# A change to a kernel

A Trainium2 kernel in raw Bass. Each change is traced through the code before it is run; then its result is given, and at the end why.

## The inputs

From the reference program:

~~~python
D_MODEL = 1024
BATCH = 1
SEQ = 256
DEPTH = 2
GRID_W = 64
CTX_LEN = 256
HEAD_DIM = 64
EPS = 1e-6
NEG = -1e30
FOURIER_WIDTH = D_MODEL // 2
FOURIER_GROUPS = 4
FOURIER_GROUP_CH = FOURIER_WIDTH // FOURIER_GROUPS
WIN_Q_HEADS = (D_MODEL // 2) // HEAD_DIM
WIN_KV_HEADS = 2
WIN_RADIUS = 128
WIN_BLOCK = 128
EV_IN_WIDTH = FOURIER_WIDTH + (WIN_Q_HEADS + 2 * WIN_KV_HEADS) * HEAD_DIM
EV_OUT_WIDTH = FOURIER_WIDTH + WIN_Q_HEADS * HEAD_DIM
NA_HEADS = D_MODEL // HEAD_DIM
NA_KH = 8
NA_KW = 16
ROPE_THETA = 10000.0
ROPE_FREQS = HEAD_DIM // 4
D_FF = ((8 * D_MODEL // 3 + 255) // 256) * 256
N_EVEN = (DEPTH + 1) // 2
N_ODD = DEPTH // 2
DEPTH_2 = 1
N_META = 16
D_HY = 512
HY_GROUPS = 8
HY_SHORT = 3
HY_EMB = 33
HY_BANDS = (HY_EMB - 1) // 2
HY_FFN = 64
HY_TARGET = 1e-2
HY_DECAY_HI = 0.3
HY_DECAY_LO = 1.5
D_RG = 1024
RG_HEADS = 8
RG_HEAD_DIM = D_RG // RG_HEADS
RG_CONV = 4
RG_C = 8.0
PEER_HEADS = 8
N_KEYS = 128
N_EXPERTS = N_KEYS * N_KEYS
D_KEY = 256
def setup_inputs(seed=0):
    out = dict(first_inputs(seed))
    for name, value in second_inputs(seed + 1).items():
        if name != "x":
            out[name + "_2"] = value
    return out
def setup_inputs(seed=0):
    import zlib
    import numpy as np
    out = dict(_drawn_inputs(seed))
    spreads = {}
    factors = {'norm1_g': 5.924,
     'norm2_g': 3.662,
     'ev_q_norm': 8.0,
     'ev_k_norm': 8.0,
     'ev_sink': 8.0,
     'od_q_norm': 8.0,
     'od_k_norm': 8.0,
     'od_rel_bias': 8.0,
     'g_final_2': 24.985,
     'b_gate_2': 54.832,
     'hy_freq_2': 37.477,
     'rg_gate_b_2': 200.0,
     'g_ffn_2': 200.0,
     'meta_2': 8.0,
     'g_mix_2': 8.0,
     'hy_conv_b_2': 8.0,
     'hy_w1_2': 2.699,
     'hy_b1_2': 2.699,
     'hy_w2_2': 2.814,
     'hy_b2_2': 3.702,
     'hy_w3_2': 2.704,
     'hy_b3_2': 3.581,
     'rg_conv_b_2': 64.0,
     'rg_gate_w_2': 18.192,
     'rg_lambda_2': 60.672}
    for name, (base, spread) in spreads.items():
        noise = np.random.default_rng([zlib.crc32(name.encode()), seed]).standard_normal(out[name].shape)
        drawn = base * np.exp(spread * noise) if base else spread * noise
        out[name] = __import__('jax').numpy.asarray(drawn.astype(out[name].dtype))
    for name, factor in factors.items():
        out[name] = (out[name] * factor).astype(out[name].dtype)
    return out
~~~

## The kernel

This version passes the check below. Parts that the changes do not touch are left out, as marked.

~~~python
from contextlib import ExitStack
import numpy as np
import concourse.bass as bass
from concourse import mybir
F32 = mybir.dt.float32
F32R = mybir.dt.float32r
U32 = mybir.dt.uint32
ALU = mybir.AluOpType
ACT = mybir.ActivationFunctionType
AX = mybir.AxisListType.X
P = 128
D = 1024
DC = D // P
L = 256
C = 256
T = L + C
# ... lines 17 to 23 left out
LT = META + L
# ... lines 25 to 31 left out
KEYS = 128
PH = 8
TOPK = 16
RING = 6
PARTS = 3
# ... lines 37 to 42 stand in the diff
          ("hy_out", 4), ("w_out2", 8), ("wq", 16), ("peer", 2 * KEYS)]
SLOT = {}
_at = 0
for _n, _c in STREAM:
    SLOT[_n] = _at
    _at += _c
NSLOTS = _at
SPLIT = ("ev_in", "ffn_gu0", "ffn_d0", "od_in", "ffn_gu1", "ffn_d1", "peer")
ORD = {}
# ... lines 52 to 59 left out
TILES = [("ev_in", 10), ("ev_out", 8), ("ffn_gu0", 2 * FC), ("ffn_d0", 8), ("od_in", 24), ("od_out", 8),
# ... lines 61 to 70 left out
PAR = {}
_at = 0
for _n, _c in PARAMS:
    PAR[_n] = _at
# ... lines 75 to 81 left out
R0 = 26624
SQ10, R10 = 24576, 25600
# ... lines 84 to 117 left out
Y0 = 0
GF0 = 2048
FS0 = 3072
Q0, S0, S20, TS0, TI0, TIF0 = 0, 6144, 10240, 14336, 14848, 15360
CD0, CD20, CS0, CI0 = 15872, 19968, 24064, 24320
# ... lines 123 to 129 stand in the diff
    SM[_n] = _at
    _at += _c
NSM = _at
PAR0 = SMALL0 + NSM
# ... lines 134 to 145 stand in the diff
        ring = ctx.enter_context(nc.sbuf_tensor("weight_ring", [P, RING * 1024], F32))
        with nc.sbuf_tensor("main_zone", [P, TAIL0], F32) as main_zone:
            with nc.sbuf_tensor("tail_zone", [P, SMALL0 - TAIL0], F32) as tail_zone:
                pass
        with nc.sbuf_tensor("residual_place", [P, H0], F32):
            with nc.sbuf_tensor("act_parts", [P, 2 * DC * T], F32R) as act_parts:
                with nc.sbuf_tensor("ffn_hidden_parts", [P, 2 * FC * T], F32R) as ffn_hidden_parts:
                    with nc.sbuf_tensor("first_w_parts", [P, PARTS * 2 * 1024], F32R) as first_w_parts:
                        pass
        ctx.enter_context(nc.sbuf_tensor("gates_place", [P, TAIL0], F32))
        n2_parts = ctx.enter_context(nc.sbuf_tensor("n2_parts", [P, 2 * DC * L], F32R))
        w_parts = ctx.enter_context(nc.sbuf_tensor("w_parts", [P, PARTS * 2 * 1024], F32R))
# ... lines 158 to 160 left out
        fwp = first_w_parts[:, :].rearrange("p (r h n) -> p r h n", r=PARTS, h=2)
        n2p = n2_parts[:, :].rearrange("p (h c n) -> p h c n", h=2, c=DC)
        wp = w_parts[:, :].rearrange("p (r h n) -> p r h n", r=PARTS, h=2)
        ap_ = a_parts[:, :].rearrange("p (r h n) -> p r h n", r=3, h=2)
        bank = [ctx.enter_context(nc.psum_tensor(f"bank{i}", [P, 512], F32)) for i in range(8)]
        def sem(name):
            return ctx.enter_context(nc.semaphore(name))
        def view(at, *dims, parts=P):
            n = int(np.prod(dims))
            if at >= SMALL0:
                v = small_zone[0:parts, at - SMALL0:at - SMALL0 + n]
            elif at >= TAIL0:
                assert at + n <= SMALL0
                v = tail_zone[0:parts, at - TAIL0:at - TAIL0 + n]
            else:
                assert at + n <= TAIL0
                v = main_zone[0:parts, at:at + n]
            if len(dims) == 2:
                return v.rearrange("p (a b) -> p a b", a=dims[0])
            if len(dims) == 3:
                return v.rearrange("p (a b c) -> p a b c", a=dims[0], b=dims[1])
            if len(dims) == 4:
                return v.rearrange("p (a b c d) -> p a b c d", a=dims[0], b=dims[1], c=dims[2])
            return v
        def small(name):
            return view(SMALL0 + SM[name], dict(SMALLS)[name])
        def par(name, i, parts=P):
            return view(PAR0 + PAR[name] + i, 1, parts=parts)
        ident, ones, block64, perm, iota = (small(n) for n in ("ident", "ones", "block", "perm", "iota"))
        landed = [sem(f"weights_landed{r}") for r in range(RING)]
        blocks_used = sem("weight_blocks_used")
        params_in = sem("params_in")
        x_in = sem("x_in")
        even_in = sem("even_tables_in")
        bias_in = sem("bias_in")
        hyena_in = sem("hyena_tables_in")
# ... lines 197 to 202 stand in the diff
        squares_ready = sem("squares_ready")
        sumsq_ready = sem("sumsq_ready")
        var_ready = sem("var_ready")
        std_ready = sem("std_ready")
        scaled_ready = sem("scaled_ready")
# ... lines 208 to 216 left out
        ada_rows = sem("ada_rows_ready")
        ada_rows_copied = sem("ada_rows_copied")
# ... lines 219 to 239 left out
        o_copied = sem("attention_out_copied")
# ... lines 241 to 301 left out
        H = view(H0, DC, T)
        HR = view(HR0, DC, LT)
        N2 = view(N20, DC, L)
        raw = view(P0, DC, T)
        gate_act = view(COS0, 2, T)
        TERMS = ((0, 0), (0, 1), (1, 0))
# ... lines 308 to 314 stand in the diff
            dict(src=X, n=T, out=H, sq=view(SQ0, DC, T), layer=0, which=1),
            dict(src=X, n=T, out=H, sq=view(H0, DC, T), layer=1, which=0),
            dict(src=X[:, :, 0:L], n=L, out=H[:, :, 0:L], sq=view(SQ0, DC, L), layer=1, which=1),
            dict(src=HR, n=LT, out=view(N0, DC, LT), sq=view(SQB0, DC, LT), gain="gmix"),
            dict(src=HR[:, :, META:LT], n=L, out=N2, sq=view(SQB0, DC, L), gain="gffn"),
        ]
        BEFORE = {1: "ev_out", 2: "ffn_d0", 3: "od_out", 5: "w_out2"}
# ... lines 322 to 326 left out
        V = [view(R0, 4, 1, P), view(V10, 4, 8, P)]
# ... lines 328 to 334 left out
        stat = view(ST0, 4, 2 * UNITS)
        QKN = [5, 16]
        CHUNKS = [[(4 + j, T, j // 4, SQ0 + j * T, R0 + j * T) for j in range(5)],
                  [(j, [L, T][j // 8], 2 + j // 8, SQ10 + j % 2 * T, R10 + j % 2 * T) for j in range(16)]]
        def units(l):
            for pair in range(ATT[l]["pairs"]):
                for qt in range(ATT[l]["qt"]):
                    for half in range(2):
                        yield pair, qt, half
# ... lines 344 to 347 left out
        block = ctx.enter_context(nc.Block())
        @block.sync
        def _(sp):
            def load(s):
                sp.dma_start(ring[:, (s % RING) * 1024:(s % RING + 1) * 1024], t["stream"][s, :, :]).then_inc(landed[s % RING], 16)
            for s in range(RING):
                load(s)
            def release(s):
                split, n, name, i = KIND[s - RING]
# ... lines 357 to 363 stand in the diff
            s = RING
            while s < NSLOTS:
                sem_, v = release(s)
                run = 1
                while s + run < NSLOTS and release(s + run) == (sem_, v + run):
# ... lines 369 to 385 left out
        @block.tensor
        def _(pe):
            def weights(s, i=None):
                v = 16 * (s // RING + 1)
                pe.wait_ge(landed[s % RING], v if i is None else i * 16 + v)
                return ring[:, (s % RING) * 1024:(s % RING + 1) * 1024].rearrange("p (k m) -> p k m", k=8)
            def bank_of(n, i=None):
                if n >= LB:
                    pe.wait_ge(tile_free, n - LB + 1 if i is None else i * RING + (n - LB + 1))
                return bank[n % LB]
            def project(name, count, rhs, w, start=0, until=None, normed_by=None):
                s0, n0 = SLOT[name], TILE[name]
                def tile(j, i=None):
                    wb = weights(s0 + j, i)
                    o = bank_of(n0 + j, i)
                    for k in range(DC):
                        if j == 0 and normed_by is not None:
                            pe.wait_ge(normed, DC * normed_by + k + 1)
                        mm = pe.matmul(o[:, 0:w], wb[:, k, :], rhs[:, k, :], start=(k == 0), stop=(k == DC - 1))
                        if k == 0:
                            mm.then_inc(blocks_used, 1)
# ... lines 407 to 421 left out
            def packed(name, tiles, chunks, rhs, w):
                for m in range(tiles):
                    o = bank_of(TILE[name] + m)
                    for k in range(chunks):
                        b = m * chunks + k
                        if b % 8 == 0:
                            wb = weights(SLOT[name] + b // 8)
                        mm = pe.matmul(o[:, 0:w], wb[:, b % 8, :], rhs(m, k), start=(k == 0), stop=(k == chunks - 1))
# ... lines 430 to 446 stand in the diff
                mm = pe.matmul(bank[6][:, 0:d["n"]], ones, d["sq"][:, c, :], start=(c == 0), stop=(c == DC - 1))
                if c == DC - 1:
                    mm.then_inc(sumsq_ready, 1)
# ... lines 450 to 458 stand in the diff
            def fourier():
                pr = projections[0]
                chan = view(DFTE0, 2 * P)
                toks = view(DFTE0 + 256, 2, 2, L)
                pe.wait_ge(even_in, 16 * 4)
                evacuated(pe, "ev_in", 10)
# ... lines 465 to 499 left out
            def rotate(j):
# ... lines 501 to 503 left out
                pe.matmul(bank[2 + j % 2][:, 0:T], perm, projections[0][:, CHUNKS[0][j][0], :],
                          start=True, stop=True).then_inc(rot_ready, 1)
            def v_turn(l, j):
                c0, done = [(9, 0), (16, 1)][l]
                evacuated(pe, ["ev_in", "od_in"][l], c0 + j + 1)
                if done + j >= 2:
                    pe.wait_ge(vt_copied, done + j - 1)
                for kt in range(4):
                    mm = pe.transpose(bank[6 + (done + j) % 2][:, kt * P:(kt + 1) * P],
                                      projections[l][:, c0 + j, kt * P:(kt + 1) * P], ident)
                mm.then_inc(vt_ready, 1)
            def attention(l):
# ... lines 516 to 520 left out
                def scores(i):
                    pair, qt, half = us[i]
                    h = slice(64 * half, 64 * half + 64)
# ... lines 524 to 530 left out
                def turn(i):
# ... lines 532 to 534 left out
                    for kt in range(4):
                        mm = pe.transpose(bank[2 + i % 2][:, kt * P:(kt + 1) * P],
                                          att_e[:, i % 2, kt * P:(kt + 1) * P], ident)
                    mm.then_inc(pt_ready, 1)
                def values(i):
                    pair, qt, half = us[i]
# ... lines 541 to 547 left out
                for i in range(UNITS + 3):
                    if i < UNITS:
                        scores(i)
                        n = len(fill[l])
                        for f in fill[l][i * n // UNITS:(i + 1) * n // UNITS]:
                            ada(*f)
# ... lines 554 to 558 left out
            def split_block(n, i=None):
                pe.wait_ge(w_lo, n + 1 if i is None else i * RING + (n + 1))
                return fwp[:, n % PARTS].rearrange("p h (k m) -> p h k m", k=DC)
            def split_tile(name, j, w, k_norm, i=None):
                wb = split_block(ORD[name] + j, i)
                o = bank_of(TILE[name] + j, i)
                for k in range(DC):
                    if j == 0:
                        pe.wait_ge(normed, DC * k_norm + k + 1)
                    for n, (hw, hx) in enumerate(TERMS):
                        mm = pe.matmul(o[:, 0:w], wb[:, hw, k, :], fin[:, hx, k, 0:w],
# ... lines 570 to 581 left out
            def down(l, w):
                evacuated(pe, f"ffn_gu{l}", 2 * FC)
                name = f"ffn_d{l}"
                for m in range(DC):
                    o = bank_of(TILE[name] + m)
                    for k in range(FC):
                        b = m * FC + k
                        if b % 8 == 0:
                            wb = split_block(ORD[name] + b // 8)
                        for n, (hw, hx) in enumerate(TERMS):
                            mm = pe.matmul(o[:, 0:w], wb[:, hw, b % 8, :], fhid[:, hx, k, 0:w],
                                           start=(k == 0 and n == 0), stop=(k == FC - 1 and n == 2))
                            if b % 8 == 0 and n == 0:
                                mm.then_inc(parts_begun, 1)
                    mm.then_inc(tile_ready, 1)
                    if l == 0 and m >= 1:
                        square_sum(2, m - 1)
                if l == 0:
# ... lines 600 to 620 stand in the diff
                    qk_sum(0, j - 5)
# ... lines 622 to 628 stand in the diff
                split_tile("od_in", j, T, 2)
                if 1 <= j <= 16:
                    qk_sum(1, j - 1)
# ... lines 632 to 638 stand in the diff
            pe.wait_ge(normed, DC * 5)
            n0 = view(N0, DC, LT)
            z = view(FILT0, LT, parts=EMB)
            w1 = view(FILT0 + LT, HF, parts=EMB)
            w2 = view(FILT0 + LT + HF, HF, parts=HF)
            w3 = view(FILT0 + LT + 2 * HF, 2 * HY, parts=HF + 1)
# ... lines 645 to 647 left out
            def rg_gates(d):
                pe.wait_ge(xc_ready, d + 1)
                name = f"rg_gate{d}"
                for m in range(16):
                    o = bank_of(TILE[name] + m)
                    if m % 8 == 0:
                        wb = weights(SLOT[name] + m // 8)
                    xc = view(XC0, RC, LT)[:, m % 8, :]
                    for h in range(2):
                        a, b = h * LT // 2, (h + 1) * LT // 2
                        mm = pe.matmul(o[:, a:b], wb[:, m % 8, :], xc[:, a:b], start=True, stop=True)
                        if h == 0 and m % 8 == 0:
                            mm.then_inc(blocks_used, 1)
# ... lines 661 to 698 left out
            for tt in range(3):
                if tt >= 1:
                    pe.wait_ge(ut_copied, tt)
                for c in range(HC):
                    mm = pe.transpose(bank[6 + tt % 2][0:TTW[tt], c * P:(c + 1) * P],
                                      vx[:, c, tt * P:tt * P + TTW[tt]], ident)
# ... lines 705 to 721 left out
            project_and_sum("w_out2", view(MG0, DC, L), L, 5)
# ... lines 723 to 741 left out
            for n, at in enumerate((E1F0, E2F0, GV0)):
                for tt in range(QT):
                    mm = pe.transpose(bank[4 + n][:, tt * P:(tt + 1) * P], view(at, QT, P)[:, tt, :], ident)
# ... lines 745 to 747 left out
            for n in range(4):
                for j in range(4):
                    c, tt = (n % 2) * 4 + j, n // 2
                    mm = pe.matmul(acc[n][:, j * P:(j + 1) * P], HR[:, c, META + tt * P:META + (tt + 1) * P], ident,
# ... lines 752 to 754 left out
            def gate_tokens(i=None):
                def at(v, per):
                    return v if i is None else i * per + v
                for g in range(4):
                    pe.wait_ge(oh1, at(4 * g + 4, 16))
                    pe.wait_ge(oh2, at(g // 2 + 1, 2))
                    if g % 2:
                        pe.wait_ge(oh2_pool, at(g // 2 + 1, 2))
                    if i is not None:
                        pe.wait_ge(gate_copied, at(g - 3, 4))
# ... lines 765 to 774 left out
            def up(e, b, i=None):
                pe.wait_ge(w_lo, B + b + 1 if i is None else i * RING + (B + b + 1))
                w = wp[:, (B + b) % PARTS].rearrange("p h (k m) -> p h k m", k=DC)
# ... lines 778 to 784 left out
            def spread(e, b, i=None, last=False):
                pe.wait_ge(ea_ready, e + 1 if i is None else i * 3 + (e + 1))
                pe.wait_ge(w_lo, B + b + 1 if i is None else i * RING + (B + b + 1))
                for n in range(4):
                    for m, (ha, hw) in enumerate(TERMS):
                        mm = pe.matmul(acc[n][:, :], ap_[:, e % 3, ha, (n // 2) * P:(n // 2 + 1) * P],
                                       wp[:, (B + b) % PARTS, hw, (n % 2) * 512:(n % 2 + 1) * 512], start=False,
# ... lines 792 to 807 left out
        @block.scalar
        def _(act):
            links = [0]
            def link(ins):
                links[0] += 1
                ins.then_inc(act_chain, 1)
                act.wait_ge(act_chain, links[0])
# ... lines 815 to 820 stand in the diff
                    if k == 0:
                        act.wait_ge(x_in, 32)
                    else:
                        act.wait_ge(x_ready, 1)
# ... lines 825 to 836 stand in the diff
                    return
                for c in range(DC):
                    act.wait_ge(scaled_ready, DC * k + c + 1)
                    for a, b, s in halves(d["n"]):
                        shift = MOD[:, d["layer"], 24 * d["which"] + c, s:s + 1]
# ... lines 842 to 846 left out
            def project_in(l, name, j, first):
                if j == 0:
                    high(name, PARTS - 1)
                b = tile(name, j)
                if first <= j < first + QKN[l]:
                    c, w, g, sq_at, r_at = CHUNKS[l][j - first]
# ... lines 853 to 855 left out
                act.activation(projections[l][:, j, :], b[:, :], ACT.Copy).then_inc(tile_free, 1)
                if j + PARTS < dict(TILES)[name]:
                    high(name, j + PARTS)
# ... lines 859 to 863 left out
            def v_copy(l, j):
# ... lines 865 to 868 left out
                act.activation(V[l][:, :, j, :], bank[6 + (done + j) % 2][:, :].rearrange("p (k n) -> p k n", k=4),
                               ACT.Copy).then_inc(vt_copied, 1)
            def attention(l):
                u0 = l * UNITS
                for i in range(UNITS + 2):
# ... lines 874 to 881 left out
                    if 0 <= j < UNITS:
# ... lines 883 to 885 left out
                        act.activation(att_pt[:, j % 2], bank[2 + j % 2][:, :].rearrange("p (k n) -> p k n", k=4),
                                       ACT.Copy).then_inc(pt_copied, 1)
            def high(name, b, i=None, parts=None):
                s, n = SLOT[name] + b, ORD[name] + b
                v = 16 * (s // RING + 1)
                act.wait_ge(landed[s % RING], v if i is None else i * 16 + v)
                if n >= PARTS:
                    act.wait_ge(parts_begun, n - PARTS + 2 if i is None else i * RING + (n - PARTS + 2))
                parts = fwp if parts is None else parts
                act.activation(parts[:, n % PARTS, 0, :], ring[:, (s % RING) * 1024:(s % RING + 1) * 1024],
                               ACT.Copy).then_inc(w_hi, 1)
            def ffn(l, w):
                name = f"ffn_gu{l}"
                high(name, PARTS - 1)
                for m in range(FC):
# ... lines 901 to 903 left out
                    act.activation(gate_act[:, m % 2, 0:w], b[:, 0:w], ACT.Silu).then_inc(silu_ready, 1)
                    for b in (2 * m + 3, 2 * m + 4):
                        if b < 2 * FC:
                            high(name, b)
                done = 0
                for m in range(DC):
                    until = down_blocks(m)
                    for b in range(done, until):
                        high(f"ffn_d{l}", b)
                    done = until
                    if l == 0:
                        if m == DC - 1:
                            for b in range(PARTS - 1):
                                high("od_in", b)
                        square(2, m)
            def before_ffn(l):
                for c in range(DC):
                    if c == DC - 1:
                        for b in range(PARTS - 1):
# ... lines 923 to 929 stand in the diff
                if j >= 6:
                    qk_root(0, j - 6)
            qk_root(0, 4)
            for u in range(9):
                if u < 8:
                    act.wait_ge(f1_ready, u + 1)
                    if u >= 2:
                        act.wait_ge(f2_ready, u - 1)
                    act.activation(view(SQ0 + 4096 + 512 * (u % 2), 512), bank[4 + u % 2][:, :], ACT.Copy).then_inc(f1_copied, 1)
                if u >= 1:
                    v = u - 1
                    act.wait_ge(f2_ready, v + 1)
# ... lines 942 to 947 stand in the diff
            norm(2)
            for j in range(24):
                project_in(1, "od_in", j, 0)
                if 2 <= j < 18:
                    qk_root(1, j - 2)
# ... lines 953 to 958 stand in the diff
            norm(4)
            XC, RG, IG, TG = (view(a, RC, LT) for a in (XC0, RG0, IG0, TG0))
            hid = view(HID0, 4, LT)
            ut, uf, kf = view(UT0, 3, HY), view(UF0, 2, 3, HY), view(KF0, 2, 3, HY)
            def split2(a, b):
                for j in range(a, b):
                    name, first = [("w_in2a", 0), ("w_in2b", 16), ("w_in2c", 28)][(j >= 16) + (j >= 28)]
                    p = tile(name, j - first)[:, 0:LT]
                    if j < 8:
                        last = act.activation(PR[:, 12 + j, :], p, ACT.Copy)
                    elif j < 16:
                        last = act.activation(PR[:, 12 + j, :], p, ACT.Gelu_apprx_tanh)
                    elif j < 28:
                        last = act.activation(PR[:, j - 16, :], p, ACT.Copy)
# ... lines 973 to 992 left out
            def dft_copy(n):
# ... lines 994 to 996 left out
                act.activation([uf, kf][kind // 2][:, kind % 2, f, :], bank[4 + k % 2][:, :], ACT.Copy).then_inc(dft_copied, 1)
# ... lines 998 to 1020 left out
            for m in range(DC):
                p = tile("rg_out", m)
                act.activation(MG[:, m, :], p[:, 0:L], ACT.Copy).then_inc(tile_free, 1)
            for tt in range(3):
                act.wait_ge(ut_ready, tt + 1)
                act.activation(ut[0:TTW[tt], tt, :], bank[6 + tt % 2][0:TTW[tt], :], ACT.Copy).then_inc(ut_copied, 1)
# ... lines 1027 to 1034 left out
            def key_scores(g):
                for tt in range(QT):
                    n = QT * g + tt
                    act.wait_ge(ks_ready, n + 1)
                    act.activation(s[:, tt, g, :], bank[4 + n % 2][:, :], ACT.Copy).then_inc(ks_copied, 1)
            for j in range(16):
                b = tile("wq", j)
                last = act.activation(q[:, j, :], b[:, 0:L], ACT.Copy)
# ... lines 1043 to 1049 left out
            for n, at in enumerate((E1T0, E2T0, GT0)):
                act.wait_ge(picks_t, n + 1)
                act.activation(view(at, L), bank[4 + n][:, 0:L], ACT.Copy).then_inc(picks_copied, 1)
            gates = view(0, KEYS, L)
            act.wait_ge(n2_split, 1)
            with act.Fori(0, L // 16) as i:
                for g in range(4):
                    act.wait_ge(gate_psum, i * 4 + (g + 1))
                    act.activation(gates[:, :, bass.ds(i * 16 + 4 * g, 4)].rearrange("p e t -> p t e"),
                                   bank[g][:, :].rearrange("p (t e) -> p t e", t=4), ACT.Copy).then_inc(gate_copied, 1)
            act.wait_ge(gate_copied, L // 4)
            s0 = SLOT["peer"]
            def gelu(e, i=None):
                act.wait_ge(eu_ready, e + 1 if i is None else i * 3 + (e + 1))
                b = bank[e % 3][:, 0:L]
                act.activation(b, b, ACT.Gelu_apprx_tanh).then_inc(gelu_ready, 1)
            high("peer", 0, None, wp)
            for e in range(3):
                high("peer", 2 * e + 1, None, wp)
                gelu(e)
                high("peer", 2 * e + 2, None, wp)
            with act.Fori(1, KEYS // 3) as i:
                for e in range(3):
                    high("peer", 2 * e + 1, i, wp)
                    gelu(e, i)
                    high("peer", 2 * e + 2, i, wp)
            e = KEYS // 3 * 3
            high("peer", 2 * e + 1, None, wp)
            gelu(e)
            high("peer", 2 * e + 2, None, wp)
            gelu(e + 1)
            high("peer", 2 * KEYS - 1, None, wp)
# ... lines 1082 to 1087 left out
        @block.vector
        def _(dve):
# ... lines 1090 to 1094 left out
            def ts(o, a, s1, s2, op0, op1=None):
                if op1 is None:
                    return dve.tensor_scalar(o, a, s1, None, op0)
                return dve.tensor_scalar(o, a, s1, s2, op0, op1)
            def stt(o, a, s, b, op0, op1):
                return dve.scalar_tensor_tensor(out=o, in0=a, scalar=s, in1=b, op0=op0, op1=op1)
            def tt_(o, a, b, op):
# ... lines 1102 to 1109 stand in the diff
                g = view(PAR0 + PAR[["n1g", "n2g"][which]] + 8 * l, DC, 1).broadcast_to([P, DC, 2])
                link(tt_(GA[:, l, which], GA[:, l, which], g, ALU.mult))
            def norm(k):
                d = norms[k]
                n = d["n"]
# ... lines 1115 to 1118 left out
                shift = lambda c, s: MOD[:, d["layer"], 24 * d["which"] + c, s:s + 1]
# ... lines 1120 to 1125 left out
                for c in range(DC):
# ... lines 1127 to 1130 left out
                    for a, b, s in halves(n):
                        last = stt(raw[:, c, a:b], d["src"][:, c, a:b], GA[:, d["layer"], d["which"], c, s:s + 1],
# ... lines 1133 to 1141 left out
            def qk_norm(l):
                base = sum(QKN[:l])
                name = ["ev_in", "od_in"][l]
                count = dict(TILES)[name]
                first, lag = [(4, 1), (0, 1)][l]
                split = PARTS - 1
                for j, (c, w, g, sq_at, r_at) in enumerate(CHUNKS[l]):
                    while split < min(count, first + j + lag + PARTS + 1):
# ... lines 1150 to 1171 left out
                tt_(projections[0][:, 4:9, :], view(R0, 5, T), view(SQ0, 5, T), ALU.add).then_inc(qk_ready, 1)
            def attention(l):
# ... lines 1174 to 1180 left out
                for i in range(UNITS + 3):
                    if i < UNITS:
                        pair, qt, half = us[i]
# ... lines 1184 to 1188 left out
                        if l == 0:
                            dve.tensor_copy(s[:, T:T + 1], par("sink", pair + 4 * half))
                            last = stt(s[:, 0:T], b[:, 0:T], HD ** -0.5, mask_e[:, qt, :], ALU.mult, ALU.add)
                        else:
# ... lines 1193 to 1195 left out
                            last = stt(s[:, 0:L], b[:, 0:L], HD ** -0.5, bias[qt][pair // 4][:, 2 * (pair % 4) + half, :], ALU.mult, ALU.add)
# ... lines 1197 to 1206 left out
                    if 0 <= j < UNITS:
                        pair, qt, half = us[j]
                        h = slice(64 * half, 64 * half + 64)
                        dve.wait_ge(o_ready, u0 + j + 1)
                        dve.tensor_copy(H[h, MIXC[l] + pair, qt * P:(qt + 1) * P], bank[4 + j % 2][h, 0:P]).then_inc(o_copied, 1)
            def residual(name, l, chunk, w):
                for m in range(DC):
                    if m == DC - 1:
                        for n in range(PARTS - 1):
# ... lines 1216 to 1220 left out
            def low(name, b, i=None, parts=None):
                s, n = SLOT[name] + b, ORD[name] + b
                dve.wait_ge(w_hi, n + 1 if i is None else i * RING + (n + 1))
                parts = fwp if parts is None else parts
                tt_(parts[:, n % PARTS, 1, :], ring[:, (s % RING) * 1024:(s % RING + 1) * 1024],
                    parts[:, n % PARTS, 0, :].bitcast(F32), ALU.subtract).then_inc(w_lo, 1)
            def ffn(l, w):
                name = f"ffn_gu{l}"
                low(name, PARTS - 1)
# ... lines 1230 to 1240 left out
                for m in range(DC):
# ... lines 1242 to 1244 left out
                    done = until
                    if l == 0 and m == DC - 1:
                        for n in range(PARTS - 1):
                            low("od_in", n)
                    b = tile(name, m)
# ... lines 1250 to 1255 stand in the diff
            mods(0, 0)
            norm(0)
            qk_norm(0)
            attention(0)
            mods(0, 1)
            mods(1, 0)
            residual("ev_out", 0, 16, T)
# ... lines 1263 to 1268 left out
            residual("od_out", 1, 16, L)
# ... lines 1270 to 1275 left out
            lam = view(PAR0 + PAR["rlam"], 16)
# ... lines 1277 to 1315 left out
            def rg_scan(d):
                dve.wait_ge(mult_ready, d + 1)
                first = slice(0, 1) if d == 0 else slice(LT - 1, LT)
                link(dve.memset(TG[:, :, first], 1.0))
# ... lines 1320 to 1443 left out
            for g in range(PH // 2):
# ... lines 1445 to 1467 left out
                for half, (rank, dst) in enumerate(((CHF0, E1F0), (CLF0, E2F0))):
                    span = slice(2 * g * TOPK, 2 * (g + 1) * TOPK)
                    for tt in range(QT):
                        last = tt_(EQ[:, tt], view(rank, QT, P)[:, tt, span].unsqueeze(2).broadcast_to([P, 2 * TOPK, TOPK]),
                                   small("iota16").unsqueeze(1).broadcast_to([P, 2 * TOPK, TOPK]), ALU.is_equal)
                    link(last)
                    for tt in range(QT):
                        for j in range(2):
                            e = EQ[:, tt, j * TOPK:(j + 1) * TOPK, :]
                            key = TIh[:, tt * PH + 2 * g + j, half, :]
# ... lines 1478 to 1489 left out
            def rows(i=None):
                def col(v, j, n=1):
                    return v[:, j:j + n] if i is None else v[:, bass.ds(i * 16 + j, n)]
                for g in range(2):
                    if i is not None:
                        dve.wait_ge(gate_psum, i * 4 + (2 * g - 2))
                    tt_(one2[:, 8 * g:8 * g + OWN2, :], col(e2, 8 * g, OWN2).unsqueeze(2).broadcast_to([P, OWN2, P]),
                        iota.unsqueeze(1).broadcast_to([P, OWN2, P]), ALU.is_equal).then_inc(oh2, 1)
                    for j in range(8 * g, 8 * g + 8):
                        ts(one1[:, j, :], iota, col(e1, j), col(gt, j), ALU.is_equal, ALU.mult).then_inc(oh1, 1)
# ... lines 1500 to 1504 left out
            s0 = SLOT["peer"]
            def activate(e, i=None):
                p = bank[e % 3][:, 0:L]
                dve.wait_ge(gelu_ready, e + 1 if i is None else i * 3 + (e + 1))
                g = gates[:, e, :] if i is None else gates[:, bass.ds(i * 3 + e, 1), :].rearrange("p a t -> p (a t)")
                tt_(p, p, g, ALU.mult).then_inc(a_full, 1)
                dve.wait_ge(a_full, e + 1 if i is None else i * 3 + (e + 1))
                if i is not None:
# ... lines 1513 to 1516 left out
                dve.wait_ge(a_hi, e + 1 if i is None else i * 3 + (e + 1))
# ... lines 1518 to 1545 left out
        @block.gpsimd
        def _(pool):
            pool.dma_start(view(SMALL0, NSM), t["smalls"][:, :]).then_inc(params_in, 16)
            pool.dma_start(view(PAR0, NPAR), t["params"][:, :]).then_inc(params_in, 16)
# ... lines 1550 to 1557 left out
            pool.tensor_tensor(view(R0, 5, T), projections[0][:, 4:9, :],
# ... lines 1559 to 1588 left out
            pool.dma_start(view(FILT0, LT, parts=EMB), t["hyena_z"][:, :]).then_inc(hyena_in, 16)
            pool.dma_start(view(FILT0 + LT, HF, parts=EMB), t["hy_w1"][:, :]).then_inc(hyena_in, 16)
            pool.dma_start(view(FILT0 + LT + HF, HF, parts=HF), t["hy_w2"][:, :]).then_inc(hyena_in, 16)
            pool.dma_start(view(FILT0 + LT + 2 * HF, 2 * HY, parts=HF + 1), t["hy_w3"][:, :]).then_inc(hyena_in, 16)
# ... lines 1593 to 1597 left out
            staged = view(ST0, 2, 8 - OWN2)
# ... lines 1599 to 1601 left out
            def second_rows(g):
                for j in range(8 - OWN2):
                    last = pool.tensor_scalar(one2[:, 8 * g + OWN2 + j], iota, staged[:, g, j:j + 1], None, ALU.is_equal)
# ... lines 1605 to 1621 left out
def tables():
    f = np.float32
    smalls = np.zeros((P, NSM), f)
    smalls[:, SM["ident"]:SM["ident"] + P] = np.eye(P)
    smalls[:, SM["ones"]:SM["ones"] + P] = 1
    smalls[:, SM["block"]:SM["block"] + P] = np.kron(np.eye(2), np.ones((64, 64)))
    perm = np.zeros((P, P), f)
    for m in range(P):
        if m % 32 < 16:
            perm[m + 16, m] = -1
        else:
            perm[m - 16, m] = 1
# ... lines 1634 to 1639 stand in the diff
    cos, sin = np.ones((P, T), f), np.zeros((P, T), f)
    for m in range(P):
        a = ang[:, (m % 64) // 32 * 16 + m % 16].astype(np.float64)
        cos[m, :L], sin[m, :L] = np.cos(a), np.sin(a)
    c = 2 * np.pi * (np.outer(np.arange(P), np.arange(P)) % P) / P
    n = 2 * np.pi * (np.outer(np.arange(L), np.arange(L)) % L) / L
    scale = 1 / np.sqrt(P * L)
    chan = np.concatenate([np.cos(c) * scale, np.sin(c) * scale], 1)
    toks = np.stack([np.cos(n), -np.sin(n)]).reshape(2, 2, P, L).transpose(2, 0, 1, 3).reshape(P, -1)
    dft_even = np.concatenate([chan, toks], 1).astype(f)
    me = np.zeros((T, T), f)
    q, k = np.arange(L)[:, None], np.arange(L)[None]
    me[:L, :L] = np.where(np.abs(k - q) <= 128, 0, NEG)
    me[L:, :L] = NEG
    mask_even = me.reshape(4, P, T).transpose(1, 0, 2).reshape(P, -1)
    cq = np.arange(64)
# ... lines 1656 to 1659 left out
    a = 2 * np.pi * (np.outer(np.arange(LT), np.arange(nf)) % N) / N
    def rows(m, n):
        o = np.zeros((3 * P, n))
        o[:m.shape[0], :m.shape[1]] = m
        return o.reshape(3, P, n).transpose(1, 0, 2).reshape(P, -1).astype(f)
# ... lines 1665 to 1671 left out
    w = (f(2 * np.pi / LT) * np.arange(LT, dtype=f))[:, None]
# ... lines 1673 to 1675 left out
    return dict(smalls=smalls, rope_cos=cos, rope_sin=sin, dft_even=dft_even, mask_even=mask_even,
# ... lines 1677 to 1679 left out
def tiled(w):
    k, m = w.shape[0] // P, w.shape[1] // P
    return packed8(w.reshape(k, P, m, P).transpose(2, 0, 1, 3).reshape(m * k, P, P))
def packed8(parts):
    return np.ascontiguousarray(parts.reshape(-1, 8, P, P).transpose(0, 2, 1, 3)).reshape(-1, P, 8 * P)
def woven(a, b):
    return np.stack([a, b], 1).reshape(-1, P, 8 * P)
def layout(x):
    pair = np.concatenate([np.arange(64) + 64 * h for j in range(4) for h in (j, j + 4)])
    ev_in, ev_out = x["ev_w_in"][0], x["ev_w_out"][0]
    ev_in = np.concatenate([ev_in[:, :512], ev_in[:, 512 + pair], ev_in[:, 1024:]], 1)
    ev_out = np.concatenate([ev_out[:512], ev_out[512 + pair]], 0)
    u = np.ascontiguousarray(x["peer_u_2"][0].reshape(KEYS, KEYS, DC, P).transpose(1, 3, 2, 0)).reshape(KEYS, P, D)
    v = x["peer_v_2"][0].reshape(KEYS, KEYS, D).transpose(1, 0, 2)
    parts = {
        "ev_in": tiled(ev_in), "ev_out": tiled(ev_out),
        "od_in": tiled(x["od_w_in"][0]), "od_out": tiled(x["od_w_out"][0]),
        "hy_out": tiled(x["hy_out_2"][0]),
        "rg_out": tiled(x["rg_out_2"][0]), "w_out2": tiled(x["w_out_2"][0]), "wq": tiled(x["peer_wq_2"][0]),
        "peer": np.concatenate([u[0:1], woven(u[1:], v[:-1]), v[-1:]], 0),
    }
    w2 = x["w_in_2"][0]
    w2 = tiled(np.concatenate([w2[:, 1536:3584], w2[:, :1536], w2[:, 3584:]], 1))
    parts["w_in2a"], parts["w_in2b"], parts["w_in2c"] = w2[:16], w2[16:28], w2[28:]
# ... lines 1704 to 1710 stand in the diff
    stream = np.empty((NSLOTS, P, 1024), np.float32)
    for name, count in STREAM:
        assert parts[name].shape[0] == count, (name, parts[name].shape)
        stream[SLOT[name]:SLOT[name] + count] = parts.pop(name)
    def cols(a):
        a = np.asarray(a)
        return a.reshape(-1, P).T
# ... lines 1718 to 1721 left out
    vals = {
        "c": np.stack([x["c"][0].reshape(DC, P).T, x["c_ctx"].reshape(DC, P).T], 2).reshape(P, 16),
# ... lines 1724 to 1735 left out
    cq = np.arange(64)
    dc = np.clip(cq[None] - cq[:, None] + 15, 0, 30)
    rb = x["od_rel_bias"][0][:, 4:11][:, :, dc].transpose(0, 2, 1, 3).reshape(16, 64, 7 * 64)
    return dict(
# ... lines 1740 to 1742 left out
        keysT=x["peer_keys_2"][0].transpose(3, 0, 1, 2).reshape(P, -1), g_final=x["g_final_2"],
# ... lines 1744 to 1759 left out
~~~

## The check

Each version is built for the chip and then run in the instruction-level simulator with its race detector on. The run must end, and the outputs must be finite and agree with the reference within bounds. A version can fail by a data race, a semaphore race, a deadlock, NaN or inf, wrong values, a read of memory that it has not written, or a refusal by the build. The simulator fills memory that was never written with NaN and refuses most reads of bytes that still belong to an earlier tile. The race detector takes semaphore waits and drains, with what follows from them, as order. Queue order serves between TensorE's matmuls and transposes, except in the row-tile case below; on another engine it does not order a compute instruction's write after an earlier compute instruction's read, whatever the distance. It also counts as data races, when nothing orders them, two engines on one PSUM bank and 32-partition quadrant, reads included; two matmuls from different row tiles of one tiling mode into one bank and quadrant; and two Pool instructions in which different Q7 cores both read or both write the same 16 partitions, the cores being counted from each operand's start partition. A wait on an engine's compute instruction covers its earlier compute instructions. Most reads of SBUF or PSUM bytes last written under another tensor's name are refused, padding included.

## Change 1, to the kernel above

~~~diff
--- before.py
+++ after.py
@@ -37,6 +37,7 @@
 LB = 3
 LOWEST = -3.0e38
 OWN2 = 4
+CONDW = 42
 STREAM = [("ada0a", 16), ("ev_in", 10), ("ada0b", 32), ("ada1a", 16), ("ev_out", 8), ("ffn_gu0", 2 * FC), ("ffn_d0", FC),
           ("od_in", 24), ("ada1b", 32), ("od_out", 8), ("ffn_gu1", 2 * FC), ("ffn_d1", FC),
           ("w_in2a", 16), ("rg_gate0", 2), ("w_in2b", 12), ("rg_gate1", 2), ("w_in2c", 16), ("rg_out", 8),
@@ -123,7 +124,8 @@
 CH0, CL0, CHF0, CLF0, EQ0, EQ20 = 24576, 24832, 25088, 25344, 25600, 27648
 E1F0, E2F0, GV0, GM0 = 29696, 29952, 30208, 30464
 TAIL0 = 32768
-SMALLS = [("ident", 128), ("ones", 128), ("block", 128), ("perm", 128), ("iota", 128), ("iota16", 16)]
+SMALLS = [("ident", 128), ("ones", 128), ("block", 128), ("perm", 128), ("iota", 128), ("iota16", 16),
+          ("pick", 12)]
 SM = {}
 _at = 0
 for _n, _c in SMALLS:
@@ -134,12 +136,14 @@
 MOD0 = PAR0 + NPAR
 GA0 = MOD0 + 192
 CS_0 = GA0 + 64
-ST0 = CS_0 + 16
+ST0 = CS_0 + DC * CONDW
 RS0 = ST0 + 256
 SP0 = RS0 + 512
 NSMALL = SP0 + 96 - SMALL0
 ATT = [dict(pairs=4, qt=4), dict(pairs=8, qt=2)]
 UNITS = 32
+def ada_strip(k, half):
+    return (2 * k + k // 4 % 2) % 4 ^ half
 def build(nc, t, out):
     with ExitStack() as ctx:
         small_zone = ctx.enter_context(nc.sbuf_tensor("small_zone", [P, NSMALL], F32))
@@ -197,6 +201,7 @@
         meta_in = sem("meta_tokens_in")
         keys_in = sem("keys_in")
         gfinal_in = sem("gfinal_in")
+        cond_cleared = sem("cond_cleared")
         cond_ready = sem("cond_ready")
         ada_ready = sem("ada_ready")
         mods_ready = sem("mods_ready")
@@ -308,7 +313,10 @@
         rstd = view(RS0, T)
         MOD = view(MOD0, 2, 48, 2)
         GA = view(GA0, 2, 2, DC, 2)
-        silu_c = view(CS_0, DC, 2)
+        cond = view(CS_0, DC, CONDW)
+        ada_cols = [bank[7][:, 0:32], bank[7][:, 0:96], bank[7][:, 0:64]]
+        ada_sums = [view(R0 + 1024, 2, 512), view(R0 + 1024, 2, 512), view(SQ10, 2, 512)]
+        ADA_BANKS = [(0, 1), (6, 7), (6, 7)]
         PR = view(PR0, 44, LT)
         norms = [
             dict(src=X, n=T, out=H, sq=view(SQ0, DC, T), layer=0, which=0),
@@ -357,7 +365,7 @@
                 if split:
                     return w_lo, n + 1
                 if name == "ada0a" and KIND[s - RING + 1][0]:
-                    return ada_rows, 4
+                    return ada_rows, 1
                 if KIND[s - RING + 1][0]:
                     return tile_free, TILE[name] + dict(TILES)[name]
                 return blocks_used, n + 2
@@ -430,17 +438,29 @@
                         if b % 8 == 0:
                             mm.then_inc(blocks_used, 1)
                     mm.then_inc(tile_ready, 1)
-            def ada(name, j, col, signal=False):
-                wb = weights(SLOT[name] + j)
-                o = bank[6 if name == "ada1a" else 7][:, col:col + 2]
-                for k in range(DC):
-                    mm = pe.matmul(o, wb[:, k, :], silu_c[:, k, :], start=(k == 0), stop=(k == DC - 1))
-                    if k == 0:
+            def ada(phase, name, b, row, first, last):
+                wb = weights(SLOT[name] + b).rearrange("p k m -> p (k m)")
+                k = b % DC
+                for half in range(2):
+                    strip = 32 * ada_strip(k, half)
+                    mm = pe.matmul(bank[ADA_BANKS[phase][half]][strip:strip + 32, :],
+                                   cond[:, k, 10 - 2 * row:42 - 2 * row], wb[:, half * 512:(half + 1) * 512],
+                                   start=(first and k in (0, 1, 4, 5)), stop=(last and k in (2, 3, 6, 7)))
+                    if half == 0:
                         mm.then_inc(blocks_used, 1)
-                if signal:
-                    mm.then_inc(ada_ready, 1)
-            fill = [[("ada0b", j, 32 + 2 * j, j == 31) for j in range(32)] + [("ada1a", j, 2 * j, j == 15) for j in range(16)],
-                    [("ada1b", j, 32 + 2 * j, j == 31) for j in range(32)]]
+                if last and k == DC - 1:
+                    mm.then_inc(ada_rows, 1)
+            def ada_turn(phase):
+                nj = [2, 6, 4][phase]
+                pe.wait_ge(ada_rows_copied, 2 * (phase + 1))
+                o = ada_cols[phase].rearrange("p (j m s) -> p j m s", m=DC, s=2)
+                for m in range(DC):
+                    mm = pe.matmul(o[:, :, m, :], ada_sums[phase][:, m // 4, m % 4 * P:(m % 4 + 1) * P],
+                                   small("pick")[:, 0:2 * nj], start=True, stop=True)
+                mm.then_inc(ada_ready, 1)
+            fill = [[(1, name, b, row0 + b // DC, row0 + b // DC == 0, row0 + b // DC == 5)
+                     for name, n, row0 in (("ada0b", 32, 0), ("ada1a", 16, 4)) for b in range(n)],
+                    [(2, "ada1b", b, b // DC, b // DC == 0, b // DC == 3) for b in range(32)]]
             def square_sum(k, c):
                 d = norms[k]
                 pe.wait_ge(squares_ready, squared(k, c))
@@ -450,9 +470,11 @@
             def norm(k):
                 for c in range(DC):
                     square_sum(k, c)
-            def project_and_sum(name, rhs, w, k):
+            def project_and_sum(name, rhs, w, k, phase=None):
                 for m in range(DC):
                     project(name, DC, rhs, w, m, m + 1)
+                    if m == 0 and phase is not None:
+                        ada_turn(phase)
                     if m >= 1:
                         square_sum(k, m - 1)
                 square_sum(k, DC - 1)
@@ -600,21 +622,11 @@
                     square_sum(2, DC - 1)
             pe.wait_ge(params_in, 32)
             pe.wait_ge(cond_ready, 1)
-            for j in range(16):
-                wb = weights(SLOT["ada0a"] + j)
-                for k in range(DC):
-                    mm = pe.matmul(bank[j // 4][0:2, (j % 4) * P:(j % 4 + 1) * P], silu_c[:, k, :], wb[:, k, :],
-                                   start=(k == 0), stop=(k == DC - 1))
-                    if k == 0:
-                        mm.then_inc(blocks_used, 1)
-                if j % 4 == 3:
-                    mm.then_inc(ada_rows, 1)
-                if j == 7:
+            for b in range(16):
+                ada(0, "ada0a", b, b // DC, b // DC == 0, b // DC == 1)
+                if b == 7:
                     norm(0)
-            for j in range(16):
-                pe.wait_ge(ada_rows_copied, j // 4 + 1)
-                mm = pe.transpose(bank[7][:, 2 * j:2 * j + 2], view(R0 + j * P, P, parts=2), ident[0:2, 0:2])
-            mm.then_inc(ada_ready, 1)
+            ada_turn(0)
             for j in range(10):
                 split_tile("ev_in", j, T, 0)
                 if j >= 5:
@@ -622,7 +634,7 @@
             fourier()
             v_turn(0, 0)
             attention(0)
-            project_and_sum("ev_out", H, T, 1)
+            project_and_sum("ev_out", H, T, 1, 1)
             gate_up(0, T)
             down(0, T)
             for j in range(24):
@@ -632,7 +644,7 @@
             for j in range(8):
                 v_turn(1, j)
             attention(1)
-            project_and_sum("od_out", H[:, :, 0:L], L, 3)
+            project_and_sum("od_out", H[:, :, 0:L], L, 3, 2)
             gate_up(1, L)
             down(1, L)
             norm(4)
@@ -815,6 +827,11 @@
             def square(k, c):
                 evacuated(act, BEFORE[k], c + 1)
                 act.activation(norms[k]["sq"][:, c, :], norms[k]["src"][:, c, :], ACT.Square).then_inc(squares_ready, 1)
+            def ada_copy(phase):
+                act.wait_ge(ada_rows, phase + 1)
+                for half in range(2):
+                    act.activation(ada_sums[phase][:, half, :], bank[ADA_BANKS[phase][half]][:, :],
+                                   ACT.Copy).then_inc(ada_rows_copied, 1)
             def norm(k):
                 d = norms[k]
                 if k not in BEFORE:
@@ -825,12 +842,9 @@
                         act.wait_ge(meta_in, 16)
                     act.activation(d["sq"], d["src"], ACT.Square).then_inc(squares_ready, 1)
                     if k == 0:
-                        for g in range(4):
-                            if g == 3:
-                                for b in range(PARTS - 1):
-                                    high("ev_in", b)
-                            act.wait_ge(ada_rows, g + 1)
-                            act.activation(view(R0 + g * T, T, parts=2), bank[g][0:2, :], ACT.Copy).then_inc(ada_rows_copied, 1)
+                        for b in range(PARTS - 1):
+                            high("ev_in", b)
+                        ada_copy(0)
                 act.wait_ge(var_ready, k + 1)
                 act.activation(rstd[:, 0:d["n"]], rstd[:, 0:d["n"]], ACT.Sqrt).then_inc(std_ready, 1)
                 if k >= 4:
@@ -923,7 +937,8 @@
                             high(f"ffn_gu{l}", b)
                     square(2 * l + 1, c)
             act.wait_ge(params_in, 32)
-            act.activation(silu_c, view(PAR0 + PAR["c"], DC, 2), ACT.Silu).then_inc(cond_ready, 1)
+            act.wait_ge(cond_cleared, 1)
+            act.activation(cond[:, :, 10:12], view(PAR0 + PAR["c"], DC, 2), ACT.Silu).then_inc(cond_ready, 1)
             norm(0)
             for j in range(10):
                 project_in(0, "ev_in", j, 4)
@@ -942,6 +957,7 @@
                     act.activation(H[:, v // 2, (v % 2) * L:(v % 2 + 1) * L], bank[6 + v % 2][:, 0:L], ACT.Copy).then_inc(f2_copied, 1)
             v_copy(0, 0)
             attention(0)
+            ada_copy(1)
             before_ffn(0)
             norm(1)
             ffn(0, T)
@@ -953,6 +969,7 @@
             for j in range(8):
                 v_copy(1, j)
             attention(1)
+            ada_copy(2)
             before_ffn(1)
             norm(3)
             ffn(1, L)
@@ -1102,8 +1119,9 @@
                 return dve.tensor_tensor(o, a, b, op)
             def mods(l, which):
                 a, b = [(0, 16), (16, 48)][which]
-                dve.wait_ge(ada_ready, 2 * l + which + 1)
-                p = bank[6 if (l, which) == (1, 0) else 7][:, 2 * a:2 * b].rearrange("p (a b) -> p a b", b=2)
+                phase, at = {(0, 0): (0, 0), (0, 1): (1, 0), (1, 0): (1, 64), (1, 1): (2, 0)}[l, which]
+                dve.wait_ge(ada_ready, phase + 1)
+                p = ada_cols[phase][:, at:at + 2 * (b - a)].rearrange("p (a b) -> p a b", b=2)
                 bias_ = view(PAR0 + PAR["ada_b"] + 48 * l + a, b - a, 1).broadcast_to([P, b - a, 2])
                 link(tt_(MOD[:, l, a:b], p, bias_, ALU.add))
                 link(ts(GA[:, l, which], MOD[:, l, 24 * which + 8:24 * which + 16, :], 1.0, None, ALU.add))
@@ -1250,6 +1268,7 @@
                     for a, e, s in halves(w):
                         last = stt(X[:, m, a:e], b[:, a:e], MOD[:, l, 40 + m, s:s + 1], X[:, m, a:e], ALU.mult, ALU.add)
                     last.then_inc(tile_free, 1)
+            dve.memset(cond, 0.0).then_inc(cond_cleared, 1)
             dve.wait_ge(params_in, 32)
             for b in range(PARTS - 1):
                 low("ev_in", b)
@@ -1634,6 +1653,7 @@
     smalls[:, SM["perm"]:SM["perm"] + P] = perm
     smalls[:, SM["iota"]:SM["iota"] + P] = np.arange(P)
     smalls[:, SM["iota16"]:SM["iota16"] + 16] = np.arange(16)
+    smalls[:, SM["pick"]:SM["pick"] + 12] = (np.arange(P) % 32)[:, None] == np.arange(12)
     tok = np.arange(L)
     inv = np.power(f(10000.0), -np.arange(16, dtype=f) / f(16)).astype(f)
     ang = np.concatenate([(tok // 64).astype(f)[:, None] * inv, (tok % 64).astype(f)[:, None] * inv], 1)
@@ -1704,7 +1724,7 @@
     gates = packed8(x["rg_gate_w_2"][0].reshape(32, P, P))
     parts["rg_gate0"], parts["rg_gate1"] = gates[:2], gates[2:]
     for l in range(2):
-        ada = tiled(x["ada_w"][l])
+        ada = x["ada_w"][l].reshape(DC, P, 6, 1024).transpose(2, 0, 1, 3).reshape(48, P, 1024)
         parts[f"ada{l}a"], parts[f"ada{l}b"] = ada[:16], ada[16:]
         parts[f"ffn_gu{l}"] = woven(tiled(x["ffn_w_gate"][l]), tiled(x["ffn_w_up"][l]))
         parts[f"ffn_d{l}"] = tiled(x["ffn_w_down"][l])
~~~

### Trace

1. The hunks in order.
 - Constants: `CONDW = 42`; `pick` (12 words) joins `SMALLS`; the condition buffer grows from 16 to `DC * CONDW` = 336 words; `ada_strip`.
 - New semaphore `cond_cleared`; views `cond`, `ada_cols` (bank 7), `ada_sums` (R0+1024 or SQ10), `ADA_BANKS` (0,1 then 6,7).
 - Sync: the last `ada0a` slot is released by `ada_rows` 1 instead of 4.
 - PE: `ada` streams weights as the moving operand into 32-partition strips; `ada_turn`; new `fill`; `project_and_sum` takes a phase; the old row matmuls and transposes go.
 - ACT: `ada_copy`, the silu write into columns 10:12, three calls.
 - DVE: `mods` counts and columns; memset of `cond`.
 - Host: `pick` table, and ada weights laid out by (row, k).

2. Strips. `(2*k + k//4%2)%4 ^ half` gives, for half 0 and k=0..7: 0,2,0,2,1,3,1,3; for half 1: 1,3,1,3,0,2,0,2. `start=(first and k in (0,1,4,5))` falls on the first touch of each strip in both halves. Does one start wipe another strip's bits? By the Trainium skill's page "PSUM — Partial Sum Buffer", the clear covers the bank on the written quadrants only, and M=32 writes exactly one. Stops at 2,3,6,7 are the last touches. All 128 partitions of both banks get data, so the full-bank copy reads no unwritten word.

3. Window. `cond[:, k, 10-2*row:42-2*row]`: row 0 takes 10:42, row 3 takes 4:36, row 5 takes 0:32. Data columns 10,11 land on strip partitions 2*row and 2*row+1; the others add zeros. Width 42 is just enough. Who wrote the zeros? `dve.memset(cond, 0.0).then_inc(cond_cleared, 1)`, then ACT waits for it before silu and PE waits for `cond_ready`. Ordered.

4. Weights. `reshape(DC, P, 6, 1024).transpose(2, 0, 1, 3)` makes block b = (row b//8, k b%8), matching `k = b % DC` and the row argument. Phase 1 has 32 blocks as rows 0..3, then 16 as rows 4,5; `first` is row 0, `last` row 5. Phase 2 has rows 0..3. Block counts stay 16, 48 and 32, so `STREAM` agrees.

5. Turn. Stationary is `ada_sums[..., m//4, 128 columns]`, K=128; moving is `pick[:, 0:2*nj]`, one where p%32 == j. The product sums the four strips, which together hold all eight k for each half: half 0 in its bank, half 1 in the other. The output goes to (j, m, s), so the column is (8j+m)*2+s. `mods` reads 32 at 0, 64 at 0, 32 at 64, 64 at 0: the widths of (0,0), (0,1), (1,0), (1,1). Output has shape [128,nj,2] against a two-dimensional moving operand, with equal counts 4, 12, 8. Only a strict shape check would object, and none is printed. Each matmul starts alone, so cleared bits in bank 7 do no harm.

6. Ring release. `blocks_used` rises on the half 0 matmul of block n+1, after both matmuls of block n; the skill's "TensorE: Matmul & The Clock Gate" has matmuls complete in program order. Slot 15 waits on `ada_rows` 1, raised by block 15's half 1 matmul. `ada1a` and `ada1b` end before unsplit `ev_out` and `od_out`. No slot is freed early.

7. Phase 0 banks. `ev_in` tiles 0..2 skip the `tile_free` wait and write banks 0..2. `ada_turn(0)` waits `ada_rows_copied` 2, so both copies are finished. Norm 0 sums in bank 6 and the turn writes bank 7. ACT now runs both `high("ev_in", b)` before its `ada_rows` wait: slots 16 and 17 need slots 10 and 11 released, which PE reaches without ACT beyond the squares already issued. No cycle.

8. Phase 1 banks. Formerly only bank 7 was touched at i=0; now block 0 writes bank 6 too, where `v_turn(0, 0)` put its transposes and ACT's `v_copy(0, 0)` reads. Is `vt_copied` 1 awaited before? The opening lines of PE `attention` are left out. Evidence exists in the passing layer 1: `v_turn(1, 6)` used bank 7, `v_turn(1, 7)` waits only for 7 copies, and `ada1b` block 0 wrote bank 7 at i=0, which needs 8. In layer 0 the bank 7 Fourier copy of v=7 needed an equivalent wait, and ACT's v_copy follows that copy. Both point to a `vt_copied` wait ahead of scores. It cannot be quoted; this remains the chief ordering risk.

9. Phase 2 writes bank 6 at once also; `v_turn(1, 7)` uses bank 6, count 9. A full V wait covers it, a wait of exactly 8 would not. It rests on the same unseen lines.

10. After attention: PE does `ev_out` tile 0, then `ada_turn(1)` waits for 4 copies, then `square_sum(1, 0)` writes bank 6. Both bank reads are over by then. DVE reads bank 7 in `mods` before `residual` frees tile 0; tile 3 is the first needing that freeing. ACT calls `ada_copy(1)` before `before_ffn`, which needs DVE. The chain ACT, PE, DVE is acyclic. Phase 2 is alike with 6 copies.

11. SBUF places. `ada_sums` holds 27648..28671 in phases 0 and 1, 24576..25599 in phase 2. Phase 0 formerly wrote R0..R0+2047 on two partitions, which takes in these columns. V[0] ends at 27136. Rope chunks at R0 finish before `qk_ready`, which attention follows. `SQ0` and the attention buffers' offsets are left out, so overlap with late PE reads of `att_pt` cannot be excluded. Later overwriting is ordered through `ada_ready` and `mods`.

12. Space. Growth is 332 words, 1328 bytes. Known: ring 24576, gates_place 131072, n2_parts 16384, w_parts 24576, a_parts 6144 if its row is 256 wide, total 202752. The usable space (the skill's "SBUF — State Buffer": about 208 KiB) is about 212,800, leaving about 2,510 words; small_zone needs 668+192+64+336+256+512+96 = 2124 plus `NPAR`. `NPAR` is left out and would have to be at most about 390; `ada_b` 96, c 16, two gain tables 32 and conv tables suggest the mid-hundreds. A refusal is possible but not shown.

13. Operands: output starts at partitions 0, 32, 64, 96, N=512 fills one bank, K is the full array, so there is one row tile. The attention matmuls use other banks. Legal.

14. Weighing: arithmetic, counts and release logic close. The riskiest new access is the bank 6 write at i=0 of each attention, closed only by inference from the passing bank 7 use; space comes next. No printed line shows a failure, so the forecast is a pass.

Verdict before the run: it passes the check (chance of passing: 73 in 100).

### Result

The version passed the check. It also gave the right result on a Trainium2 chip.

## Why change 1 passed

A near version failed with a data race:

~~~text
RaceCondition: Single-core race (core 0)
WRITE(main_zone) without proper synchronization with prior op READ(main_zone) which is PE instruction #727, but this WRITE is only synchronized with PE instructions through #726.
Prior Instruction I-1625 :  PE Matmult wait:S[attention_out_copied]>=29 out=[dt.float32@bank4_set:[[512, 128], [1, 128]]] in=[dt.float32@tail_zone_set+4128:[[9728, 128], [1, 128]], dt.float32@main_zone_set+26624:[[32768, 128], [1, 128]]] start_tensor_calc=True stop_tensor_calc=False tile_size=(128, 128) tile_position=(0, 0) 
[cut]
~~~

From that version to this one:

~~~diff
--- before.py
+++ after.py
@@ -316,5 +316,5 @@
         cond = view(CS_0, DC, CONDW)
         ada_cols = [bank[7][:, 0:32], bank[7][:, 0:96], bank[7][:, 0:64]]
-        ada_sums = [view(R0, 2, 512), view(R0, 2, 512), view(SQ10, 2, 512)]
+        ada_sums = [view(R0 + 1024, 2, 512), view(R0 + 1024, 2, 512), view(SQ10, 2, 512)]
         ADA_BANKS = [(0, 1), (6, 7), (6, 7)]
         PR = view(PR0, 44, LT)
~~~

The place most easily broken is the ACT copy after attention. `ada_copy(1)` itself waits only for `ada_rows` 2, which `ada` raises inside the fill of a scores turn. ACT's own `attention(0)` before it copies the last `turn`, so its waits on PE should reach that turn too, though those lines are left out. The PE loop `for i in range(UNITS + 3)` still has `values` matmuls of the last units after both points, and they can still be reading V.

`V[0]` is `view(R0, 4, 1, P)`, words 26624 to 27135. The passing line `view(R0 + 1024, 2, 512)` writes 27648 to 28671, clear of it.

The near version wrote `view(R0, 2, 512)`, 26624 to 27647. Its first half covers all of V[0]. The message shows PE #727 reading `main_zone_set+26624` into bank4 while the write is synchronized only through #726. The read waits `attention_out_copied` >= 29, which fits unit 30 (bank 4 + 30%2). The cut message does not name the writer, but the repair moves only `ada_sums` of phases 0 and 1. Phase 0 is copied before attention, and half 1 lies past V[0], so the writer is `ada_copy(1)`, half 0.

The rule, an ACT write over a PE read needs a wait covering that read, comes from the check and the message. Before the change, the printed code had no such copy after attention.

The trace in hindsight. The forecast was right. Step 11 decided it, with "V[0] ends at 27136" beside 27648..28671, but it did not say that `ada_rows` leaves later `values` reads unordered, and step 14 ranked bank 6 as riskiest instead. Its doubt about `att_pt` closes by the message, if the tail_zone operand is `att_pt`: that read is in `tail_zone`, while `ada_sums` lies in `main_zone`.

Steps 8 and 9 rested on left-out attention lines, and step 12 on unseen `NPAR` and a guess. The result settles that the bank 6 writes raise no race in the checker and that the space suffices.

To carry over. When a copy to reused SBUF is gated by a semaphore raised in the middle of another engine's loop, list that engine's reads issued after the increment and check that the written word range misses each one or that a wait covers it.
